# A change to a kernel

A Trainium2 kernel in Tile. Each change is traced through the code before it is run; then its result is given, and at the end why.

## The inputs

From the reference program:

~~~python
D_MODEL = 1024
BATCH = 1
SEQ = 512
DEPTH = 1
HEAD_DIM = 64
FOX_HEADS = 8
FOX_WIDTH = FOX_HEADS * HEAD_DIM
DIFF_HEADS = 4
DIFF_QK_WIDTH = DIFF_HEADS * 2 * HEAD_DIM
DIFF_V_DIM = 2 * HEAD_DIM
DIFF_V_WIDTH = DIFF_HEADS * DIFF_V_DIM
IN_WIDTH = 3 * FOX_WIDTH + FOX_HEADS + 2 * DIFF_QK_WIDTH + DIFF_V_WIDTH + 2 * D_MODEL
MEM_LEN = 256
CROSS_HEADS = 4
CROSS_WIDTH = CROSS_HEADS * HEAD_DIM
N_GROUPS = 4
EXPERTS_PER_GROUP = 8
N_EXPERTS = N_GROUPS * EXPERTS_PER_GROUP
TOP_K = 2
D_FF_EXPERT = 512
MOE_BLOCK = 256
Q_BLOCK = 128
ROPE_THETA = 10000.0
NORM_EPS = 1e-6
SUBLN_EPS = 1e-5
FGATE_BIAS_INIT = 3.0
kernel_name = 'hybrid_fox_diffattn_hmoe_block'
~~~

The reference program's inputs, by name, type and shape:

~~~text
x: float32 [1, 512, 1024]
mem: float32 [1, 256, 1024]
positions: int32 [1, 512]
g_mix: float32 [1, 1024]
w_in: float32 [1, 1024, 5128]
b_fgate: float32 [1, 8]
w_branch_a: float32 [1, 512, 1024]
w_branch_b: float32 [1, 512, 1024]
w_out: float32 [1, 1024, 1024]
lambda_q1: float32 [1, 64]
lambda_k1: float32 [1, 64]
lambda_q2: float32 [1, 64]
lambda_k2: float32 [1, 64]
g_diff_sub: float32 [1, 128]
g_cross: float32 [1, 1024]
g_mem: float32 [1, 1024]
w_cq: float32 [1, 1024, 256]
w_ckv: float32 [1, 1024, 512]
w_co: float32 [1, 256, 1024]
g_ffn: float32 [1, 1024]
w_group: float32 [1, 1024, 4]
b_group: float32 [1, 4]
w_expert: float32 [1, 1024, 32]
b_expert: float32 [1, 32]
w_exp_gate: float32 [1, 32, 1024, 512]
w_exp_up: float32 [1, 32, 1024, 512]
w_exp_down: float32 [1, 32, 512, 1024]
g_final: float32 [1024]
~~~

## The kernel

This version passes the check below. Parts that the changes do not touch are left out, as marked.

~~~python
import math
from contextlib import ExitStack
from fractions import Fraction
import concourse.bass as bass
import concourse.tile as tile
from concourse import mybir
from concourse.bass import ds
from concourse._compat import with_exitstack
F32 = mybir.dt.float32
F32R = mybir.dt.float32r
BF = mybir.dt.bfloat16
I32 = mybir.dt.int32
AF = mybir.ActivationFunctionType
OP = mybir.AluOpType
AX = mybir.AxisListType
P = 128
D = 1024
S = 512
NT = S // P
KD = D // P
MEM = 256
NE = 32
CAP = 64
QUAD = 4
NEG = -1.0e30
NPG = 18
# ... lines 27 to 33 stand in the diff
def tile_hybrid_block(
    ctx: ExitStack,
    tc: tile.TileContext,
    x, mem, w_branch_a, w_branch_b, w_out, g_mem, w_cq, w_ckv, w_co, x_t, w_inp, small_g, small_a, small_b, small_c, w_gu, w_dn, out,
):
    nc = tc.nc
    V, A, PE, G = nc.vector, nc.scalar, nc.tensor, nc.gpsimd
    cp = ctx.enter_context(tc.tile_pool(name="cp", bufs=1))
    pgp = ctx.enter_context(tc.tile_pool(name="pgp", bufs=NPG))
    ps = ctx.enter_context(tc.tile_pool(name="ps", bufs=1, space=bass.MemoryType.PSUM))
    ctx.enter_context(tc.manual_schedule())
    wstack, cstack = ExitStack(), ExitStack()
    c2 = cstack.enter_context(tc.tile_pool(name="c2", bufs=1, side="right"))
    c1 = wstack.enter_context(tc.tile_pool(name="c1", bufs=1))
    wk = wstack.enter_context(tc.tile_pool(name="wk", bufs=2))
    def page(shape, dt, name):
        return pgp.tile(list(shape), dt, name=name, tag="pg")
    bufs = {"w": 7, "pt": 5, "xn": 3, "tiny": 32, "ld": NLD}
    def work(shape, dt, name, tag="w"):
        return wk.tile(list(shape), dt, name=name, tag=tag, bufs=bufs[tag])
# ... lines 54 to 59 left out
    def bank(name, tag):
        return ps.tile([P, 512], F32, name=name, tag=tag, bufs={"a": 2, "s": 4, "y": 2}[tag])
# ... lines 62 to 64 left out
    X = [page([P, 2, D], F32, f"x{i}") for i in range(2)]
    def xt(t):
        return X[t // 2][:, t % 2]
# ... lines 68 to 77 left out
    pos_i = sma[:, 377:381].bitcast(I32)
    smc = cp.tile([P, 2 * KD], F32, name="smc")
    gfc, gfn = smc[:, 0:KD], smc[:, KD:2 * KD]
    smb = c2.tile([P, KD * 36 + 36], F32, name="smb")
# ... lines 82 to 84 left out
    XT = [page([P, 2, KD, P], F32, f"xT{i}") for i in range(2)]
# ... lines 86 to 90 left out
    class Stream:
        def __init__(self):
            self.spec, self.raw, self.hl = [], {}, {}
            self.loaded = self.done = self.next = 0
            self.lazy = False
            self.scale, self.new, self.land, self.ahead = {}, {}, {}, {}
# ... lines 97 to 99 left out
        def load(self, upto):
            while self.loaded < min(upto, 2 * len(self.spec), self.done + self.ahead.get(self.loaded // 2, NLD)):
                i, j = divmod(self.loaded, 2)
                src, k, n = self.spec[i]
                sl = slice(j * k // 2, (j + 1) * k // 2)
                if i in self.land:
                    if j == 0:
                        self.land[i] = page([P, k, n], F32, f"wr{i}")
# ... lines 108 to 112 left out
                if i in self.scale:
                    V.tensor_tensor(raw, raw, self.scale[i][:, sl, None].to_broadcast([P, k // 2, n]), op=OP.mult)
                self.loaded += 1
        def split(self, upto):
            while self.done < min(upto, 2 * len(self.spec)):
                i, j = divmod(self.done, 2)
                self.load(self.done + 1)
                _, k, n = self.spec[i]
                if j == 0:
                    self.hl[i] = [self.new.get((i, u), page)([P, k, n], F32R, f"w{u}{i}") for u in "hl"]
                hi, lo = self.hl[i]
                sl = slice(j * k // 2, (j + 1) * k // 2)
                n = k // 2 // 2 if self.done < 2 else k // 2
                for k0 in range(0, k // 2, n):
                    d = slice(sl.start + k0, sl.start + k0 + n)
                    split(hi[:, d], lo[:, d], self.raw[self.done][:, k0:k0 + n])
                self.done += 1
                self.load(self.done + 4)
        def use(self, i, j=0):
            self.split(2 * i + 1 + j)
# ... lines 133 to 135 left out
            return self.hl[i]
        def more(self):
            self.split(self.next)
    def split(hi, lo, src):
        A.activation(hi, src, AF.Copy)
        V.tensor_tensor(lo, src, hi.bitcast(F32), op=OP.subtract)
# ... lines 142 to 165 left out
    for i in range(2):
        nc.sync.dma_start(X[i], xv[:, 2 * i:2 * i + 2])
# ... lines 168 to 170 left out
    G.iota(jp, pattern=[[1, P]], base=0, channel_multiplier=-1, allow_small_or_imprecise_dtypes=True)
    identf = cp.tile([P, P], F32, name="identf")
    V.tensor_scalar(identf, jp, 0.0, None, op0=OP.is_equal)
    epsd = cp.tile([P, 1], F32, name="epsd")
# ... lines 175 to 177 left out
    onesb = c2.tile([P, P], BF, name="onesb")
    G.memset(onesb, 1.0)
    rT = c1.tile([P, NT], F32, name="rT")
    RT = c1.tile([P, S], F32, name="RT")
    def rsqrt(ss, n, inv_n, eps, name):
        v = tiny([P, n], name + "_v")
        G.tensor_scalar(v, ss, inv_n, eps, op0=OP.mult, op1=OP.add)
        y = tiny([P, n], name + "_y", I32)
        G.tensor_scalar(y, v.bitcast(I32), -0.5, float(0x5F3759DF), op0=OP.mult, op1=OP.add)
# ... lines 187 to 196 left out
    def newton(yf, v, name, y2=None):
        t = tiny([P, 1], f"{name}_t")
        V.scalar_tensor_tensor(t, yf, v, yf, op0=OP.mult, op1=OP.mult)
        V.tensor_scalar(t, t, -0.5, 1.5, op0=OP.mult, op1=OP.add)
        y2 = tiny([P, 1], f"{name}_z") if y2 is None else y2
        V.tensor_tensor(y2, yf, t, op=OP.mult)
        return y2
    def rms_stat(src, name, pool=False, out=None):
        junk = work([P, D], BF, name + "_j")
        ss = tiny([P, 1], name + "_ss")
        A.activation(junk, src, AF.Square, accum_out=ss)
        ln = tiny([P, 1], name + "_ln")
        A.activation(ln, ss, AF.Ln, scale=1.0 / D, bias=epsd)
        r0 = tiny([P, 1], name + "_r0")
        A.activation(r0, ln, AF.Exp, scale=-0.5)
# ... lines 212 to 217 left out
        G.tensor_tensor(t, r0, v, op=OP.mult)
        G.tensor_tensor(t, t, r0, op=OP.mult)
        G.tensor_scalar(t, t, -0.5, 1.5, op0=OP.mult, op1=OP.add)
        G.tensor_tensor(y, r0, t, op=OP.mult)
        return y
    def t4(dst, src, n=4):
        for j in range(n):
            PE.transpose(dst[:, j * P:(j + 1) * P], src[:, j * P:(j + 1) * P], identf)
    def mm3(o, lh, ll, rh, rl, first, last):
        PE.matmul(o, lh, rh, start=first, stop=False)
        PE.matmul(o, lh, rl, start=False, stop=False)
        PE.matmul(o, ll, rh, start=False, stop=last)
# ... lines 230 to 232 left out
    HH = [page([P, 4, S], F32R, f"hh{q}") for q in range(2)]
    HL = [page([P, 4, S], F32R, f"hl{q}") for q in range(2)]
    def hk(H, k, sl=slice(0, S)):
        return H[k // 4][:, k % 4, sl]
    fv = page([P, NT, 512], F32, "fv")
    def nat_unit(chunk, t, dst, d0, name, nt=1, tag="a"):
# ... lines 239 to 244 left out
        def evac():
            for i in range(nt):
                A.activation(dst[:, t + i, d0:d0 + 256], o[:, 256 * i:256 * i + 256], AF.Copy, scale=rT[:, t + i:t + i + 1])
# ... lines 248 to 254 left out
    def h_split(t, qs=(0, 1)):
        sl = slice(t * P, (t + 1) * P)
        for q in qs:
            split(HH[q][:, :, sl], HL[q][:, :, sl], xT(t, 4 * q, 4))
    def h_gain(t, k0=0, n=KD):
        v = xT(t, k0, n)
        V.tensor_tensor(v, v, gm[:, k0:k0 + n, None].to_broadcast([P, n, P]), op=OP.mult)
# ... lines 262 to 264 left out
    for i in range(14):
        PE.matmul(warm[:, 0:P], identf, identf, start=True, stop=True)
# ... lines 267 to 270 left out
    W.split(1)
    h_gain(0, 4, 4)
    h_split(0, (1,))
    W.split(2)
    evs = []
    for t in range(NT):
# ... lines 277 to 280 left out
        if t == 1:
            split(lg[:, :, 0:8], lg[:, :, 8:16], lg_r)
            W.split(3)
# ... lines 284 to 292 left out
    for k in range(KD):
        PE.matmul(pz[0:16, :], lg[:, k, :], hk(HH, k), start=(k == 0), stop=False)
        PE.matmul(pz[0:16, :], lg[:, k, :], hk(HL, k), start=False, stop=(k == KD - 1))
    pR = bank("pR", "y")
    for t in range(NT):
        PE.matmul(pR[:, t * P:(t + 1) * P], rT[:, t:t + 1].to_broadcast([P, P]), identf, start=True, stop=True)
# ... lines 299 to 301 left out
    zT = work([16, S], F32, "zT")
    V.tensor_tensor(zT, pz[0:16, :], RT[0:16], op=OP.mult)
    fqk = {}
    def fox_unit(c, w, j):
        if c not in fqk:
            fqk[c] = [page([P, 2, 2, S], F32R, f"fqk{c}{u}") for u in "hl"]
        h, l = (t[:, w, j] for t in fqk[c])
        sc = 0.125 if w == 0 else 1.0
        def evac(j, o):
            v = work([P, S], F32, f"fn{w}{c}{j}")
            V.tensor_tensor(v, o, RT, op=OP.mult)
            A.activation(h, v, AF.Copy, scale=sc)
            V.scalar_tensor_tensor(l, v, sc, h.bitcast(F32), op0=OP.mult, op1=OP.subtract)
# ... lines 315 to 317 left out
    for t in range(NT):
        PE.transpose(pzt[:, t * 16:t * 16 + 16], zT[:, t * P:(t + 1) * P], identf[0:16, 0:16])
# ... lines 320 to 322 left out
    V.tensor_tensor(zt, zv[:, :, 0:8], bf[:, None, :].to_broadcast([P, NT, 8]), op=OP.add)
# ... lines 324 to 330 left out
    A.activation(lna, ea, AF.Ln, bias=1.0)
    logf = work([P, NT, 8], F32, "logf")
    V.scalar_tensor_tensor(logf, zf, 0.0, lna, op0=OP.min, op1=OP.subtract)
    trif = c1.tile([P, P], F32, name="trif")
    V.tensor_scalar(trif, jp, 0.0, None, op0=OP.is_ge)
    identb = c1.tile([P, P], BF, name="identb")
    V.tensor_scalar(identb, jp, 0.0, None, op0=OP.is_equal)
    maskb = c1.tile([P, P], BF, name="maskb")
    V.tensor_scalar(maskb, jp, 0.0, NEG, op0=OP.is_gt, op1=OP.mult)
    ltb = c2.tile([P, P], BF, name="ltb")
    V.tensor_scalar(ltb, jp, 0.0, None, op0=OP.is_ge)
    cT = big("cT", (64, S), F32R)
    jm = c1.tile([64, 8], F32, name="jm")
    G.iota(jm, pattern=[[-1, 8]], base=0, channel_multiplier=1, allow_small_or_imprecise_dtypes=True)
    jm2 = c1.tile([64, 8], F32, name="jm2")
    V.tensor_scalar(jm2, jm, 0.0, -1.0, op0=OP.is_equal, op1=OP.mult)
    V.tensor_scalar(jm, jm, 32.0, -1.0, op0=OP.is_equal, op1=OP.mult)
    sel8 = c1.tile([64, 8], F32R, name="sel8")
    V.tensor_tensor(sel8, jm, jm2, op=OP.add)
# ... lines 350 to 352 left out
    for u in range(NT):
        PE.matmul(pc[:, 8 * u:32], onesf if u else trif, logf[:, 0:NT - u].rearrange("p t c -> p (t c)"),
# ... lines 355 to 360 left out
    for t in range(NT):
        PE.transpose(pct[0:8, t * P:(t + 1) * P], cq[:, t, :], identf)
    ev()
    A.activation(cT[0:8], pct[0:8, :], AF.Copy)
    V.tensor_tensor(cT[32:40], pct[0:8, :], cT[0:8].bitcast(F32), op=OP.subtract)
# ... lines 366 to 373 left out
    def rotary_angles():
        G.tensor_scalar(gcc, gcc, 0.125, None, op0=OP.mult)
        G.tensor_tensor(wr, wr, gfc[:, :, None].to_broadcast([P, KD, 36]), op=OP.mult)
        rot["sc"] = page([P, 16, P], F32, "rt")
# ... lines 378 to 380 left out
        G.tensor_tensor(ang, pf[:, :, None].to_broadcast([P, NT, 32]), invf[:, None, :].to_broadcast([P, NT, 32]),
# ... lines 382 to 386 left out
        G.tensor_scalar(k, ang, float(1 / turn), MAGIC, op0=OP.mult, op1=OP.add)
# ... lines 388 to 391 left out
        G.tensor_tensor(k, k, kh, op=OP.subtract)
        rest = turn
        for i in range(4):
            p = cut(float(rest), 11 if i < 3 else 24)
            rest -= Fraction(p)
            for part in (kh, k):
                G.tensor_scalar(kp, part, p, None, op0=OP.mult)
                G.tensor_tensor(ang, ang, kp, op=OP.subtract)
        rot["ang"] = ang
    def rotary_tables():
# ... lines 402 to 404 left out
        G.tensor_tensor(z2, hf, hf, op=OP.mult)
# ... lines 406 to 412 left out
        G.tensor_tensor(sp, sp, hf, op=OP.mult)
        cn = horner([(-1.0) ** i / math.factorial(2 * i) for i in range(8)], scratch(10))
        sn = scratch(7)
        G.tensor_tensor(sn, sp, cn, op=OP.mult)
        G.tensor_scalar(sn, sn, 2.0, None, op0=OP.mult)
        cs = scratch(8)
        G.tensor_tensor(cs, sp, sp, op=OP.mult)
        G.tensor_scalar(cs, cs, -2.0, 1.0, op0=OP.mult, op1=OP.add)
        for i, (src, nm) in enumerate(((cs, "c"), (sn, "s"))):
            d4 = rot["sc"][:, 12 * i:12 * i + 4].rearrange("p t (a b) -> p t a b", b=32)
            G.tensor_copy(d4, src[:, :, None, :].to_broadcast([P, NT, 4, 32]))
            rot["d4" + nm] = d4
    def rotary_spread():
        r = big("rot", (P, 2, S))
        for i, nm in enumerate("cs"):
# ... lines 428 to 433 left out
    def lam_calc():
# ... lines 435 to 443 left out
        V.scalar_tensor_tensor(lam, es[0], LAM0, es[1], op0=OP.add, op1=OP.subtract)
    YAH = page([P, 4, S], F32R, "yah")
    YAL = page([P, 4, S], F32R, "yal")
    def qk_mm(banks, rows, d, j, q0, n):
        for u, w in ((0, 0), (0, 1), (1, 0)):
            for o, r0 in zip(banks, rows):
                r = slice(r0, r0 + 64)
                PE.matmul(o[:, 0:n], d[u][r, 0, j, q0:q0 + P], d[w][r, 1, j, 0:n], start=(u + w == 0), stop=False)
    class Fox:
# ... lines 453 to 462 left out
        def scores(self):
            pr, b, n = self.pr, self.b, self.n
# ... lines 465 to 469 left out
        def soft(self):
            pr, b, n = self.pr, self.b, self.n
# ... lines 472 to 477 left out
            c2 = cq[:, b, 2 * pr:2 * pr + 2]
# ... lines 479 to 502 left out
        def av(self):
            pr, b = self.pr, self.b
# ... lines 505 to 516 left out
    late = []
# ... lines 518 to 543 left out
    class Diff:
# ... lines 545 to 555 left out
        def soft(self):
# ... lines 557 to 561 left out
            for i in range(4):
                V.tensor_reduce(mx[:, i:i + 1], self.banks[i][:, 0:n], axis=AX.X, op=OP.max)
                V.tensor_scalar(bi[:, i:i + 1], mx[:, i:i + 1], -0.125, None, op0=OP.mult)
                t = work([P, S], F32, f"T{g}{b}{i}")
                A.activation(t[:, 0:n], self.banks[i][:, 0:n], AF.Exp, bias=bi[:, i:i + 1], scale=0.125,
# ... lines 567 to 569 left out
        def combine(self):
# ... lines 571 to 575 left out
            for u in range(2):
                p1, p2 = self.p[2 * u], self.p[2 * u + 1]
                V.tensor_scalar(p2[:, 0:n], p2[:, 0:n], rl[:, 2 * u + 1:2 * u + 2], None, op0=OP.mult)
                V.scalar_tensor_tensor(p1[:, 0:n], p1[:, 0:n], ri[:, 2 * u:2 * u + 1], p2[:, 0:n],
                                       op0=OP.mult, op1=OP.subtract)
# ... lines 581 to 584 left out
        def copy(self):
            self.pt = []
            for i in range(2):
                r = half([P, S], F32, f"pd{self.g}{self.b}{i}")
                (V.tensor_copy if i == 0 else A.copy)(r[:, 0:self.n], self.tb[i][:, 0:self.n])
                self.pt.append(r)
        def av(self):
# ... lines 592 to 595 left out
            for u in range(2):
                h = 2 * g + u
                for j in range(b + 1):
                    PE.matmul(yo[:, b % 2, u], self.pt[u][:, j * P:(j + 1) * P], dv[:, j, h * P:(h + 1) * P],
# ... lines 600 to 609 left out
        def scale(self):
            yn = work([P, 4, P], F32, f"zn{self.g}{self.b}")
            V.tensor_tensor(yn, self.yo.rearrange("p t h d -> p (t h) d"),
                            self.r4[:, :, None].to_broadcast([P, 4, P]), op=OP.mult)
            self.yn = yn
        def finish(self):
            g, b = self.g, self.b
            pt = bank(f"tz{g}{b}", "a")
            for u in range(2):
                for hh in range(2):
                    PE.transpose(pt[:, (2 * hh + u) * P:(2 * hh + u + 1) * P], self.yn[:, 2 * u + hh, :], identf)
            ptv = pt.rearrange("p (h q) -> p h q", h=2)
            def evac():
                yh = YB["h"][:, 2 * g:2 * g + 2, (b - 1) * P:(b + 1) * P]
                yl = YB["l"][:, 2 * g:2 * g + 2, (b - 1) * P:(b + 1) * P]
                A.activation(yh, ptv, AF.Copy, scale=gs8)
                V.scalar_tensor_tensor(yl, ptv, gs8, yh.bitcast(F32), op0=OP.mult, op1=OP.subtract)
# ... lines 627 to 629 left out
    def mem_load():
        M["x"] = page([P, 2, D], F32, "mt")
        nc.sync.dma_start(M["x"], mem[0].rearrange("(t p) d -> p t d", p=P))
        M["g"] = gvec(g_mem, "gb_mem")
    def mem_stat():
        ss = tiny([P, 2], "nm_ss")
        for t in range(2):
            junk = work([P, D], BF, f"nm{t}_j")
# ... lines 638 to 642 left out
    def mem_trans(t):
        if t == 0:
            M["h"] = page([P, KD, MEM], F32R, "mth")
            M["l"] = page([P, KD, MEM], F32R, "mtl")
        sl = slice(t * P, (t + 1) * P)
        for q in range(2):
            pt = bank(f"tm{t}{q}", "s")
            t4(pt, M["xn", t][:, q * 512:(q + 1) * 512])
            split(M["h"][:, 4 * q:4 * q + 4, sl], M["l"][:, 4 * q:4 * q + 4, sl],
# ... lines 652 to 654 left out
    def kv_unit(i, j):
        if "k" not in M:
            M["k"] = page([P, 4, MEM], F32R, "kch")
            M["v"] = c2.tile([P, 2, MEM], F32, name="cv")
# ... lines 659 to 667 left out
        if i == 0:
            return lambda: split(M["k"][:, j], M["k"][:, 2 + j], o)
        return lambda: A.activation(M["v"][:, j], o, AF.Copy)
# ... lines 671 to 683 left out
    GT = {}
    def gate_unit(br_, c, j):
        key = (br_, c // 2)
        if key not in GT:
            GT[key] = page([P, 4, S], F32, f"g{br_}{c // 2}")
        d = GT[key][:, 2 * (c % 2) + j]
        def evac(j, o):
            V.tensor_tensor(d, o, RT, op=OP.mult)
            A.activation(d, d, AF.Tanh, scale=0.5)
        return t_unit((c_ga, c_gb)[br_][c], j, evac, f"w{br_}{c}")
    MH, ML = {}, {}
    def branch_unit(br_, c, j):
# ... lines 696 to 700 left out
        def evac():
            ga = GT[br_, c][:, j]
            V.scalar_tensor_tensor(ga, ga, 1.0, o, op0=OP.add, op1=OP.mult)
            if br_ == 0:
                return
            if not MH:
                for i in range(2):
                    MH[i] = page([P, KD, S // 2], F32R, f"mh{i}")
                    ML[i] = page([P, KD, S // 2], F32R, f"ml{i}")
            V.tensor_tensor(ga, ga, GT[0, c][:, j], op=OP.add)
            for i in range(2):
                sl = slice(i * S // 2, (i + 1) * S // 2)
                A.activation(MH[i][:, 4 * c + j], ga[:, sl], AF.Copy, scale=0.5)
                V.scalar_tensor_tensor(ML[i][:, 4 * c + j], ga[:, sl], 0.5, MH[i][:, 4 * c + j].bitcast(F32),
                                       op0=OP.mult, op1=OP.subtract)
# ... lines 716 to 758 left out
    W.scale[c_cq] = gcc
# ... lines 760 to 763 left out
    its = [Fox(pr, b) for pr in range(4) for b in range(NT)] + [Diff(g, b) for g in range(2) for b in range(NT)]
    def unit():
        ev = None
        while ev is None:
# ... lines 768 to 772 left out
    for n, it in enumerate(its):
        it.scores()
        it.soft()
        while late:
            late.pop(0)()
        fe = rows() if rows is not None else None
        ev = unit()
        if fe is not None:
            fe()
        fin2 = prev.av() if prev is not None else None
# ... lines 783 to 792 left out
        if n == 7:
            dv = page([P, NT, 512], F32, "dv")
        it.combine()
        if fin is not None and isinstance(done, Diff):
            done.scale()
        W.more()
        if isinstance(it, Diff):
            ev()
            while late:
                late.pop(0)()
# ... lines 803 to 812 left out
        if isinstance(it, Fox) and it.b == NT - 1 and it.pr < 3:
            Fox(it.pr + 1, 0).prep()
        if n == 15:
            YB["h"] = page([P, 4, S], F32R, "ybh")
            YB["l"] = page([P, 4, S], F32R, "ybl")
# ... lines 818 to 827 left out
    prev.scale()
# ... lines 829 to 831 left out
    while units:
        unit()()
        if len(units) == 4:
            X = [page([P, 2, D], F32, f"xr{i}") for i in range(2)]
            for i in range(2):
                nc.sync.dma_start(X[i], xv[:, 2 * i:2 * i + 2])
        if len(units) < 4:
            W.split(2 * c_wo[1] + 2 - len(units))
    A.preload_act_table_set("natural_log_exp_and_others")
    wstack.close()
    pg2 = ctx.enter_context(tc.tile_pool(name="pg2", reuse_waits="tile", bufs=NPG2))
    gq = ctx.enter_context(tc.tile_pool(name="gq", reuse_waits="tile", bufs=1))
    wk = wstack.enter_context(tc.tile_pool(name="wk2", reuse_waits="tile", bufs=2))
    bufs = {"w": 1, "tiny": 32, "q": 2, "qt": 1, "y": 1, "hT": 2, "R": NT}
# ... lines 846 to 848 left out
    def out_unit(t, c, *more):
        wh, wl = W.hl[c_wo[c]]
# ... lines 851 to 863 left out
    CX = {}
    def x_stat(t, name, pool=False):
        CX[name, t] = rms_stat(xt(t), f"{name}{t}", pool)
    def cross_trans(t):
        CX["h", t] = c = page2([P, 2, KD, P], F32R, f"chl{t}")
# ... lines 869 to 871 left out
        for q in range(2):
            split(c[:, 0, 4 * q:4 * q + 4], c[:, 1, 4 * q:4 * q + 4], pts[q].rearrange("p (a b) -> p a b", b=P))
    def cross_q(t):
        c = CX["h", t]
        wh, wl = W.hl[c_cq]
        o = bank(f"cq{t}", "a")[:, 0:256]
        gemm(o, KD, lambda k: c[:, 0, k], lambda k: c[:, 1, k], lambda k: wh[:, k, :], lambda k: wl[:, k, :])
        CX["q", t] = q = work([P, 256], F32, f"cqn{t}", "q")
        A.activation(q, o, AF.Copy, scale=CX["nc", t])
    def cross_qt(t):
        pt = bank(f"cqt{t}", "s")
        t4(pt, CX["q", t], 2)
        CX["qt", t] = q = work([P, 2, 2, P], F32R, f"cqT{t}", "qt")
        split(q[:, 0], q[:, 1], pt[:, 0:256].rearrange("p (a b) -> p a b", b=P))
    def cross_scores(t):
        CX["s", t] = banks = [bank(f"cs{t}{i}", "s") for i in range(2)]
        q, k = CX["qt", t], M["k"]
        for m in range(2):
            for u, w in ((0, 0), (0, 1), (1, 0)):
                for i in range(2):
                    r = slice(64 * i, 64 * i + 64)
                    PE.matmul(banks[i][:, m * MEM:(m + 1) * MEM], q[r, u, m], k[r, 2 * w + m], start=(m + u + w == 0),
                              stop=(u == 1), skip_group_check=True)
    def cross_soft(t):
        mx = tiny([P, 4], f"cmx{t}")
        CX["l", t] = ls = tiny([P, 4], f"cls{t}")
        CX["pp", t] = pp = page2([P, 2, 2, S], F32, f"cp{t}")
        CX["p", t] = p = [pp[:, 0, i].rearrange("p (m k) -> p m k", m=2) for i in range(2)]
        for i in range(2):
            b = CX["s", t][i]
            V.tensor_reduce(mx[:, 2 * i:2 * i + 2], b.rearrange("p (m k) -> p m k", m=2), axis=AX.X, op=OP.max,
# ... lines 903 to 906 left out
    def cross_scale(t):
        ri = tiny([P, 4], f"cri{t}")
        V.reciprocal(ri, CX["l", t])
        for i in range(2):
            p = CX["p", t][i]
            for m in range(2):
                V.tensor_scalar(p[:, m], p[:, m], ri[:, 2 * i + m:2 * i + m + 1], None, op0=OP.mult)
    def cross_ptrans(t):
        CX["pt", t] = r = []
        for i in range(2):
            b = bank(f"cpt{t}{i}", "s")
            t4(b, CX["p", t][i].rearrange("p m k -> p (m k)"))
            w = CX["pp", t][:, 1, i]
            (V.tensor_copy if i == 0 else A.copy)(w, b)
            r.append(w)
    def cross_av(t):
        yo = bank(f"cy{t}", "y")
        for m in range(2):
            for j in range(2):
                for i in range(2):
                    h = 2 * m + i
                    PE.matmul(yo[64 * i:64 * i + 64, m * P:m * P + P], M["v"][:, j, h * 64:h * 64 + 64],
                              CX["pt", t][i][:, (2 * m + j) * P:(2 * m + j + 1) * P], start=(m + j == 0), stop=(j == 1),
                              skip_group_check=True)
        CX["yT", t] = y = work([P, 2, 2, P], F32R, f"cyT{t}", "y")
        split(y[:, 0], y[:, 1], yo[:, 0:256].rearrange("p (a b) -> p a b", b=P))
    def cross_out(t):
        wh, wl = W.hl[c_co]
        y = CX["yT", t]
# ... lines 936 to 941 left out
    L = cp.tile([P, NT, 36], F32, name="L")
    def ffn_split(t):
        if t % 2 == 0:
            for u in "hl":
                CX[u, t // 2] = page([P, 2, D], F32R, f"hn{u}{t // 2}")
        h, l = CX["h", t // 2][:, t % 2], CX["l", t // 2][:, t % 2]
        r = CX["nf", t]
        A.activation(h, xt(t), AF.Copy, scale=r)
        V.scalar_tensor_tensor(l, xt(t), r, h.bitcast(F32), op0=OP.mult, op1=OP.subtract)
    def ffn_stat(t):
        x_stat(t, "nf", True)
    def x_trans(t):
        CX["hT", t] = hT = work([P, KD, P], F32, f"hT{t}", "hT")
# ... lines 955 to 958 left out
    def router(t):
        hT = CX["hT", t]
        o = bank(f"lg{t}", "y")
        for k in range(KD):
            PE.matmul(o[0:36, 0:P], wr[:, k], hT[:, k], start=(k == 0), stop=(k == KD - 1))
        lT = work([36, P], F32, f"lT{t}", "q")
        V.tensor_copy(lT, o[0:36, 0:P])
        CX["lT", t] = lT
    def router_t(t):
        o = bank(f"lgt{t}", "y")
        PE.transpose(o[:, 0:36], CX["lT", t], identf[0:36, 0:36])
        V.scalar_tensor_tensor(L[:, t], o[:, 0:36], CX["nf", t], br, op0=OP.mult, op1=OP.add)
    def iota(shape, pattern, base, mult, name, pool=cp):
        t = pool.tile(shape, F32, name=name)
        G.iota(t, pattern=pattern, base=base, channel_multiplier=mult, allow_small_or_imprecise_dtypes=True)
        return t
    down4 = iota([P, 4], [[-1, 4]], 8, 0, "down4", c2)
# ... lines 976 to 981 stand in the diff
    identr = cp.tile([NE, NE], BF, name="identr")
    G.tensor_copy(identr, identf[0:NE, 0:NE])
    Mb = c2.tile([P, NT, NE], BF, name="Mb")
    Wh = [cp.tile([P, NT, NE], F32, name=f"Wh{i}") for i in range(2)]
    mm_ = cp.tile([P, NT, 3], F32, name="mm_")
    def route(t):
        R = work([P, 4, NE + 4], F32, f"R{t}", "R")
        el, ec, pn, e2 = (R[:, i, 0:NE] for i in range(4))
        g1, gp = R[:, 0, NE:NE + 4], R[:, 1, NE:NE + 4]
        gi, k0, k1 = (R[:, 2, NE + i:NE + i + 1] for i in range(3))
        mg, m0, m1 = mm_[:, t, 2:3], mm_[:, t, 0:1], mm_[:, t, 1:2]
        def g8(v):
            return v.rearrange("p (g e) -> p g e", g=4)
        def masked(out, v, pen, m):
            return lambda: V.tensor_tensor_reduce(g8(out), g8(v), pen, 1.0, -3.4e38, OP.add, OP.max, m)
        def ranked(out, v, m, down):
            return lambda: V.scalar_tensor_tensor(out, v, m, down, op0=OP.is_equal, op1=OP.mult)
        def top(k, v):
            return lambda: V.tensor_reduce(k, v, axis=AX.X, op=OP.max)
        def compare(out, v, k, op, by=None):
            return lambda: V.tensor_scalar(out, v, k, by, op0=op, **({} if by is None else {"op1": OP.mult}))
        return [
            top(mg, L[:, t, 0:4]),
# ... lines 1005 to 1007 left out
            masked(el, L[:, t, 4:36], gp[:, :, None].to_broadcast([P, 4, 8]), m0),
            ranked(ec, el, m0, down32),
            top(k0, ec),
            compare(pn, ec, k0, OP.is_equal, -3.0e38),
            lambda: G.tensor_scalar(Wh[0][:, t], ec, k0, None, op0=OP.is_equal),
# ... lines 1013 to 1015 left out
            compare(Wh[1][:, t], pn, k1, OP.is_equal),
            lambda: V.tensor_tensor(Mb[:, t], Wh[0][:, t], Wh[1][:, t], op=OP.add),
# ... lines 1018 to 1023 left out
    rk = cp.tile([P, NT, NE], F32, name="rk")
    GQ, XG = {}, {}
    def ranks(t):
        if t == 0:
            CX["pr"] = bank("pr", "y")
        for u in range(t + 1):
            PE.matmul(CX["pr"][:, t * NE:(t + 1) * NE], ltb if u == t else onesb, Mb[:, u], start=(t == 0),
                      stop=(u == t), skip_group_check=True)
        V.tensor_tensor(rk[:, t], CX["pr"][:, t * NE:(t + 1) * NE], Mb[:, t], op=OP.mult)
    def onehot(q, t):
        if t == 0:
            GQ[q] = gq.tile([P, NT, QUAD, CAP], F32R, name="G", tag="G")
        V.tensor_tensor(GQ[q][:, t], rk[:, t, QUAD * q:QUAD * q + QUAD, None].to_broadcast([P, QUAD, CAP]),
                        slot_f[:, None, :].to_broadcast([P, QUAD, CAP]), op=OP.is_equal)
    def gather(q, kb, t, o, first):
        for u in "hl":
            PE.matmul(o, CX[u, t // 2][:, t % 2, kb * P:(kb + 1) * P], GQ[q][:, t].rearrange("p e s -> p (e s)"),
                      start=(first and u == "h"), stop=(t == NT - 1 and u == "l"), skip_group_check=True)
    def gather0(t, i):
        if t == 0 and i == 0:
            CX["g0"] = [bank(f"ga{i}", "s") for i in range(4)]
        o = CX["g0"][i].rearrange("p (j s) -> p j s", j=2)
        for j in range(2):
            gather(0, 2 * i + j, t, o[:, j], t + j == 0)
    class Experts:
# ... lines 1049 to 1051 left out
        def fetch(self, new, e, i):
# ... lines 1053 to 1056 left out
            src = w[e, i] if isinstance(e, int) else w[ds(e, 1), i].rearrange("o p n -> (o p) n")
            nc.sync.dma_start(t.rearrange("p a b f -> p (a b f)"), src)
            return t
        def load(self, new):
            while self.next in EARLY:
                self.next += 1
            if self.next < 6 * NE:
# ... lines 1064 to 1066 left out
        def one(self, n, new):
            p, r = divmod(n, 12)
            a, i = (r // 4, r % 4) if r < 8 else (r % 2, 4 + (r - 8) // 2)
            if n < 6 * NE - 4:
# ... lines 1071 to 1073 left out
            if n < 6 * NE - 1:
# ... lines 1075 to 1082 left out
        def used(self, *ns):
            for n in ns:
                if n != max(EARLY):
# ... lines 1086 to 1094 left out
    W.split(2 * c_cq + 2)
    for step in """T0 N0 U20 Q0 U21 K0 T1 N1 U30 U22 W Q1 S0 M0 K1 U23 U31 N2 T2 S1 P0 Q2 M1 U32 A0 U33 K2 T3 O0 N3 S2
# ... lines 1097 to 1100 left out
        z3.5 z3.6 o2 z3.7 z3.8 z3.9 g1.2 z3.10 z3.11 g2.0 z3.12 z3.13 g2.1 g2.3 r3 g2.2 o3""".split():
# ... lines 1102 to 1104 left out
        elif f == "E":
            EX.load(page)
        elif f == "W":
            W.split(2 * c_co + 2)
# ... lines 1109 to 1115 left out
        else:
            {"N": lambda t: x_stat(t, "nc"), "F": ffn_stat, "r": ranks, "o": lambda t: onehot(0, t), "X": x_trans, "T": cross_trans, "Q": cross_q, "K": cross_qt, "S": cross_scores, "P": cross_ptrans,
             "A": cross_av, "O": cross_out, "H": ffn_split, "R": router,
             "L": router_t}[f](t)
    for n in range(len(EX.pool), RING):
        EX.load(page2 if 10 <= n < 10 + NPG2 else page)
    pr = CX["pr"]
    for u in range(NT):
        PE.matmul(pr[:, NT * NE:NT * NE + NE], onesb, Mb[:, u], start=False, stop=(u == NT - 1),
                  skip_group_check=True)
    whl = cp.tile([P, NT, NE, 2], F32R, name="whl")
    cnti = cp.tile([1, NE + 1], I32, name="cnti")
    wstack.close()
    cstack.close()
    mk = ctx.enter_context(tc.tile_pool(name="mk", reuse_waits="tile", bufs=2))
    def mt(shape, name, dt=F32, bufs=2):
        return mk.tile(list(shape), dt, name=name, tag=name, bufs=bufs)
    for n, tag in EARLY.items():
        EX.pool[n] = lambda shape, dt, name, tag=tag: mt(shape, tag, dt, 1)
        EX.one(n, EX.pool[n])
    def weights():
        ge = mt([P, NT, 4], "ge", bufs=1)
        V.tensor_tensor(ge, L[:, :, 0:4], mm_[:, :, 2:3].to_broadcast([P, NT, 4]), op=OP.subtract)
        A.activation(ge, ge, AF.Exp)
        gw = mt([P, NT], "gw", bufs=1)
        V.tensor_reduce(gw, ge, axis=AX.X, op=OP.add)
        ex = mt([P, NT], "ex", bufs=1)
        V.tensor_tensor(ex, mm_[:, :, 1], mm_[:, :, 0], op=OP.subtract)
        A.activation(ex, ex, AF.Exp)
# ... lines 1145 to 1169 stand in the diff
            for t in range(NT):
                PE.matmul(o[:, 4 * i:4 * i + 4], GQ[q][:, t, 2 * i:2 * i + 2].rearrange("p e s -> p (e s)"),
                          whl[:, t, QUAD * q + 2 * i:QUAD * q + 2 * i + 2].rearrange("p e u -> p (e u)"),
                          start=(i + t == 0), stop=(t == NT - 1), skip_group_check=True)
        w = mt([P, 2], "ws")
        for a in range(2):
            r = slice(CAP * a, CAP * a + CAP)
            V.tensor_reduce(w[r], o[r, 0:8].rearrange("p (i a u) -> p i a u", a=2, u=2)[:, :, a], axis=AX.X, op=OP.add)
        WS[2 * q], WS[2 * q + 1] = w[:, 0:1], w[:, 1:2]
    def gate_up(gu, xg, w, i):
        for j in range(2):
            for f in range(2):
                PE.matmul(gu[64 * f:64 * f + 64, :], xg(2 * i + j), w[:, :, j, 256 * f:256 * f + 256],
                          start=(i + j == 0), stop=(i + j == 4))
    def silu_mul(gu, th, h):
        A.activation(th, gu[:, 0:256], AF.Tanh, scale=0.5)
# ... lines 1186 to 1188 left out
    def hidden_t(h, hT):
        pt = bank("pth", "s")
        t4(pt, h, 2)
        A.activation(hT.rearrange("p a b s -> p (a b s)"), pt[:, 0:256], AF.Copy, scale=0.5)
# ... lines 1193 to 1195 left out
    def down(hT, w, f, y, js=(0, 1)):
        for j in js:
            for a in range(len(hT)):
                PE.matmul(y[j][64 * a:64 * a + 64, :], hT[a][:, f % 2, f // 2], w(a, f)[:, j, f % 2],
                          start=(f == 0), stop=(f == 3))
    def down_out(y, ws, rows, y2=None, js=(0, 1)):
        y2 = y2 or mt([P, 2, 2, FF], "Y", F32R, 1)
        yh, yl = y2[:, 0], y2[:, 1]
        for j in js:
            A.activation(yh[rows, j], y[j][rows], AF.Copy, scale=ws)
            V.scalar_tensor_tensor(yl[rows, j], y[j][rows], ws, yh[rows, j].bitcast(F32), op0=OP.mult, op1=OP.subtract)
        return yh[rows], yl[rows]
    at = xt
    def combine(y, oh, t):
        banks = [bank(f"cb{j}", "s") for j in range(2)]
        for u in range(2):
            for j in range(2):
                PE.matmul(banks[j], oh[:, t * P:(t + 1) * P], y[u][:, j], start=(u == 0), stop=(u == 1))
        for j in range(2):
            sl = slice(512 * j, 512 * j + 512)
            xs = at(t)[:, sl]
            V.tensor_tensor(xs, banks[j], xs, op=OP.add)
    rkT = mA[0:NE, 3].bitcast(BF)
    def slots_t(p):
        o = bank("oh", "s")
        for a in range(2):
            PE.matmul(o[64 * a:64 * a + 64, :], identr[:, 2 * p + a:2 * p + a + 1].to_broadcast([NE, CAP]), rkT,
                      start=True, stop=True)
        oh = mt([P, S], "ohT", F32R, 1)
        V.tensor_scalar(oh, o, slot_p, None, op0=OP.is_equal)
        return oh
    def ranks_t():
        prt = bank("prt", "y")
        for t in range(NT):
            PE.transpose(prt[0:NE, t * P:(t + 1) * P], rk[:, t], identf)
# ... lines 1231 to 1240 stand in the diff
                    so = page([P, 1024], F32R, "oho")
                    oh = so[0:CAP, 256:768]
                    sb = mA[:, 2, 0:16]
                    rke, wse = sb[:, 0:NT], sb[0:CAP, 4:5]
# ... lines 1245 to 1251 stand in the diff
                            V.tensor_tensor(g, rke[:, :, None].to_broadcast([P, NT, CAP]),
                                            slot_f[:, None, :].to_broadcast([P, NT, CAP]), op=OP.is_equal)
                            xg = sa[:, 256:768].rearrange("p (k s) -> p k s", k=KD)
                            for kb in range(KD):
                                o = bank("gao", "s")[:, 0:CAP]
                                for t in range(NT):
                                    for u in "hl":
                                        PE.matmul(o, CX[u, t // 2][:, t % 2, kb * P:(kb + 1) * P], g[:, t],
                                                  start=(t == 0 and u == "h"), stop=(t == NT - 1 and u == "l"))
                                V.tensor_scalar(xg[:, kb], o, gfc[:, kb:kb + 1], None, op0=OP.mult)
                            ow = bank("wso", "s")
                            for t in range(NT):
                                PE.matmul(ow[0:CAP, 0:2], g[:, t], wte[:, t], start=(t == 0), stop=(t == NT - 1))
                            V.tensor_reduce(wse, ow[0:CAP, 0:2], axis=AX.X, op=OP.add)
                            po = bank("poh", "s")
                            for t in range(NT):
                                PE.transpose(po[0:CAP, t * P:(t + 1) * P], g[:, t].bitcast(F32), identf)
                            V.tensor_copy(oh, po[0:CAP, :])
                            gu = bank("guo", "y")
                            for i in range(4):
                                gate_up(gu, lambda k: xg[:, k], pages[i], i)
                            hT = [hidden_t(silu_mul(gu, sa[:, 768:1024], sa[:, 768:1024]), slot4(sa[:, 256:512]))]
                            y = [bank(f"ydo{j}", "y") for j in range(2)]
                            for f in range(4):
                                down(hT, lambda a, f: pages[4 + f // 2], f, y)
                            y = down_out(y, wse, slice(0, CAP))
                            for t in range(NT):
                                combine(y, oh, t)
    xb = {}
    def x_bank(t):
        xb[t] = b = bank(f"xb{t}", "assy"[t])
        PE.matmul(b, identf, at(t)[:, 512:], start=True, stop=False)
# ... lines 1284 to 1291 stand in the diff
            for j in range(2):
                gather_out(0, 2 * i + j, CX["g0"][i][:, 256 * j:256 * j + 256])
    gfin = []
    def gain_rows():
        dg = page([P, KD, P], F32, "dg")
        ones = mA[:, 4, 0:P]
        G.memset(ones, 1.0)
        V.tensor_tensor(dg, identf[:, None, :].to_broadcast([P, KD, P]), gfn[:, :, None].to_broadcast([P, KD, P]),
                        op=OP.mult)
        gfin.append(gq.tile([P, D], F32, name="gfin", tag="G"))
        for j in range(2):
            o = bank(f"gf{j}", "s")
            PE.matmul(o, ones, dg[:, 4 * j:4 * j + 4].rearrange("p a b -> p (a b)"), start=True, stop=True)
            A.activation(gfin[0][:, 512 * j:512 * j + 512], o, AF.Copy)
    prev = None
    for p in range(NE // 2):
        q, qi = divmod(p, 2)
        more = q + 1 < NE // QUAD
        final = not more and qi == 1
        h = []
        for a in range(2):
            e = 2 * p + a
            sl = slice((2 * qi + a) * CAP, (2 * qi + a + 1) * CAP)
            gu = bank(f"gu{e}", "a")
            for i in range(4):
                if e == 0:
                    first_rows(i)
                gate_up(gu, lambda k: XG[q][:, k, sl], EX.pages[e, i], i)
                EX.used(12 * p + 4 * a + i)
                if e == NE - 1 and i == 0:
                    overflow()
# ... lines 1323 to 1328 stand in the diff
            if a == 0 and final:
                gain_rows()
                for t in range(NT):
                    combine(*prev, t)
        hT = [hidden_t(h[0], slot4(mA[:, 1]))]
        if p == 0:
# ... lines 1335 to 1345 stand in the diff
                combine(*prev, t)
            if t == 1:
# ... lines 1348 to 1353 stand in the diff
            break
        for f in range(4):
            down(hT, lambda a, f: EX.pages[2 * p + a, 4 + f // 2], f, y)
            if f % 2 == 1:
                EX.used(12 * p + 8 + f // 2 * 2, 12 * p + 9 + f // 2 * 2)
        prev = (down_out(y, WS[p], slice(0, P)), oh)
    A.preload_act_table_set("natural_log_exp_and_others")
    ov = out[0].rearrange("(t p) d -> p t d", p=P)
    junk, junk2 = (page([P, 512], BF, f"junk{i}") for i in range(2))
    st = mt([P, NT, 8], "st", bufs=1)
    y2 = mt([P, 2, 2, FF], "Y", F32R, 1)
    def down_half(j, fs=range(4)):
        for f in fs:
            down(hT, lambda a, f: EX.pages[2 * p + a, 4 + f // 2], f, y, (j,))
    def rows(o, t, j, first):
        for u in range(2):
            PE.matmul(o, oh[:, t * P:(t + 1) * P], y2[:, u, j], start=first and u == 0, stop=(u == 1))
# ... lines 1371 to 1374 left out
        V.tensor_tensor(xs, b, xs, op=OP.add)
# ... lines 1376 to 1385 left out
    def last(t):
# ... lines 1387 to 1390 left out
        A.activation(junk, xb[t], AF.Square, accum_out=s1)
        A.activation(ln, s1, AF.Ln, scale=1.0 / D, bias=q)
        A.activation(r0, ln, AF.Exp, scale=-0.5)
    def factor(t):
        s1, q, _, r0, v, w, r = (st[:, t, i:i + 1] for i in range(1, 8))
# ... lines 1396 to 1401 left out
    def norm(t):
        r = st[:, t, 7:8]
        xo = page([P, D], F32, "xo")
        if t == 0:
            V.tensor_scalar(xo[:, 0:512], at(t)[:, 0:512], r, None, op0=OP.mult)
        else:
            A.activation(xo[:, 0:512], at(t)[:, 0:512], AF.Copy, scale=r)
# ... lines 1409 to 1451 left out
def kernel(**inputs):
# ... lines 1453 to 1462 left out
    w2 = _np.concatenate([w[:, :1536], w[:, 1544:]], axis=1)
# ... lines 1464 to 1470 left out
    pos = cols(given["positions"].reshape(-1).astype(_np.int32)).copy().view(_np.float32)
# ... lines 1472 to 1474 left out
    small += [tiles(w[:, 1536:1544]), cols(given["g_diff_sub"]), pos, _np.zeros((P, 28), _np.float32)]
    given["small_g"] = cols(given["g_mix"])
    given["small_a"] = _np.concatenate(small, axis=1)
    given["small_b"] = _np.concatenate([tiles(_np.concatenate([given["w_group"][0], given["w_expert"][0]], axis=1)),
                                        rows(given["b_group"]), rows(given["b_expert"])], axis=1)
    given["small_c"] = _np.concatenate([cols(given["g_ffn"]), cols(given["g_final"])], axis=1)
    gate, up, down = (_np.asarray(inputs[n])[0] for n in ("w_exp_gate", "w_exp_up", "w_exp_down"))
    gu = _np.stack([w.reshape(NE, 4, 2, P, FF) for w in (gate, up)], axis=2)
    given["w_gu"] = gu.transpose(0, 1, 4, 2, 3, 5).reshape(NE, 4, P, 4 * FF)
    given["w_dn"] = down.reshape(NE, 2, 2, P, 2, FF).transpose(0, 1, 3, 4, 2, 5).reshape(NE, 2, P, 4 * FF)
# ... lines 1485 to 1488 left out
    for i, (shape, dtype) in enumerate(_OUTS):
# ... lines 1490 to 1496 left out
~~~

## The check

Each version is built for the chip and then run in the instruction-level simulator with its race detector on. The run must end, and the outputs must be finite and agree with the reference within bounds. A version can fail by a data race, a semaphore race, a deadlock, NaN or inf, wrong values, a read of memory that it has not written, or a refusal by the build. The simulator fills memory that was never written with NaN and refuses most reads of bytes that still belong to an earlier tile. Tile gives a tile its slot at its first write; tiles of one tag take their slots in the order in which the code first writes them, while other ready work may be reordered; a deadlock over slots is found when the kernel is built.

## Change 1, to the kernel above

~~~diff
--- before.py
+++ after.py
@@ -27,7 +27,9 @@
 NLD = 3
 NPG2 = 4
 RING = 15
-EARLY = {10: "Z", 11: "Y"}
+EARLY = {11: "Y"}
+COLS = 384
+RUNS = ((4, 14), (14, 22), (22, 32))
 FF = 512
 LAM0 = 0.8 - 0.6 * math.exp(-0.0)
 @with_exitstack
@@ -976,6 +978,7 @@
     down32 = iota([P, NE], [[-1, NE]], 64, 0, "down32", c2)
     slot_f = iota([P, CAP], [[1, CAP]], 1, 0, "slot_f")
     slot_p = iota([P, 1], [[0, 1]], 1, 1, "slot_p")
+    col_f = iota([P, COLS], [[1, COLS]], 1, 0, "col_f")
     ge64 = c2.tile([P, 1], F32, name="ge64")
     G.tensor_scalar(ge64, slot_p, 64.5, -64.0, op0=OP.is_gt, op1=OP.mult)
     G.tensor_tensor(slot_p, slot_p, ge64, op=OP.add)
@@ -1145,25 +1148,79 @@
         V.scalar_tensor_tensor(gw, ex, 1.0, gw, op0=OP.add, op1=OP.mult)
         V.reciprocal(gw, gw)
         V.tensor_tensor(ex, gw, ex, op=OP.mult)
-        for o, w in zip(Wh, (gw, ex)):
-            V.tensor_tensor(o, o, w[:, :, None].to_broadcast([P, NT, NE]), op=OP.mult)
-        V.tensor_tensor(Wh[0], Wh[0], Wh[1], op=OP.add)
-        split(whl[:, :, :, 0], whl[:, :, :, 1], Wh[0])
-        cnt = mt([1, NE + 1], "cnt", F32, 1)
-        V.tensor_copy(cnt[:, 0:NE], pr[0:1, NT * NE:NT * NE + NE])
-        V.tensor_reduce(cnt[:, NE:NE + 1], pr[0:1, NT * NE:NT * NE + NE], axis=AX.X, op=OP.max)
-        V.tensor_copy(cnti, cnt)
+        ws = [mt([P, NT, NE], f"we{i}", bufs=1) for i in range(2)]
+        for v, o, w in zip(ws, Wh, (gw, ex)):
+            V.tensor_tensor(v, o, w[:, :, None].to_broadcast([P, NT, NE]), op=OP.mult)
+        V.tensor_tensor(ws[0], ws[0], ws[1], op=OP.add)
+        split(whl[:, :, :, 0], whl[:, :, :, 1], ws[0])
     WS = {}
     mA = mt([P, 5, 256], "A", F32, 1)
     def gather_out(q, kb, o):
         if kb == 0:
-            XG[q] = XG[q - 1] if q else page([P, KD, QUAD * CAP], F32, "xg")
+            XG[q] = page([P, KD, QUAD * CAP], F32, "xg")
         A.activation(XG[q][:, kb], o, AF.Copy, scale=gfc[:, kb:kb + 1])
-    def gather_all(q, kb):
-        o = bank(f"ga{kb}", "s")[:, 0:QUAD * CAP]
+    off = mt([P, NE], "off", bufs=1)
+    offi = mt([1, NE], "offi", I32, 1)
+    pos = mt([P, 2, NT], "pos", bufs=1)
+    CG = {}
+    def places():
+        a, b, n = (mt([P, NE], f"pl{i}", bufs=1) for i in range(3))
+        V.tensor_copy(n, pr[:, NT * NE:NT * NE + NE])
+        V.tensor_copy(a, n)
+        d = 1
+        while d < max(j - i for i, j in RUNS):
+            V.tensor_copy(b, a)
+            for i, j in RUNS:
+                if j - i > d:
+                    V.tensor_tensor(b[:, i + d:j], a[:, i + d:j], a[:, i:j - d], op=OP.add)
+            a, b = b, a
+            d *= 2
+        V.tensor_tensor(off, a, n, op=OP.subtract)
+        V.memset(off[:, 0:QUAD], 0.0)
+        V.tensor_scalar(a, off, float(COLS - CAP), None, op0=OP.min)
+        V.tensor_copy(offi, a[0:1])
+        V.tensor_tensor(b, off, a, op=OP.subtract)
+        for r, (i, j) in enumerate(RUNS):
+            V.tensor_scalar(off[:, i:j], off[:, i:j], 2048.0 * (r + 1), None, op0=OP.add)
+        z = mt([P, NT, NE], "plz", bufs=1)
+        zz = mt([P, NT, NE], "plzz", bufs=1)
+        V.tensor_tensor(z, rk, off[:, None, :].to_broadcast([P, NT, NE]), op=OP.add)
+        for i in range(2):
+            V.tensor_tensor(zz, Wh[i], z, op=OP.mult)
+            V.tensor_reduce(pos[:, i], zz, axis=AX.X, op=OP.add)
+        V.tensor_tensor(zz, Mb, b[:, None, :].to_broadcast([P, NT, NE]), op=OP.mult)
+        V.tensor_tensor(rk, rk, zz, op=OP.add)
+        V.tensor_tensor(n, n, b, op=OP.add)
+        cnt = mt([1, NE + 1], "cnt", F32, 1)
+        V.tensor_copy(cnt[:, 0:NE], n[0:1])
+        V.tensor_reduce(cnt[:, NE:NE + 1], n[0:1], axis=AX.X, op=OP.max)
+        V.tensor_copy(cnti, cnt)
+    def run_onehot(r, t):
+        if t == 0:
+            CX["G", r] = mt([P, NT, COLS], "Gr", F32R, 1)
+            CX["p", r] = p = mt([P, 2, NT], "pr", bufs=1)
+            V.tensor_scalar(p, pos, -2048.0 * (r + 1), None, op0=OP.add)
+        p, g = CX["p", r], CX["G", r][:, t]
+        V.tensor_scalar(g, col_f, p[:, 0, t:t + 1], None, op0=OP.is_equal)
+        V.scalar_tensor_tensor(g, col_f, p[:, 1, t:t + 1], g.bitcast(F32), op0=OP.is_equal, op1=OP.add)
+    def run_gather(r, kb):
+        if kb == 0:
+            CG[0] = mt([P, KD, COLS], "CG", bufs=1)
+        o = bank(f"ga{kb}", "s")[:, 0:COLS]
         for t in range(NT):
-            gather(q, kb, t, o, t == 0)
-        gather_out(q, kb, o)
+            for u in "hl":
+                PE.matmul(o, CX[u, t // 2][:, t % 2, kb * P:(kb + 1) * P], CX["G", r][:, t],
+                          start=(t == 0 and u == "h"), stop=(t == NT - 1 and u == "l"))
+        A.activation(CG[0][:, kb], o, AF.Copy, scale=gfc[:, kb:kb + 1])
+    def windows(p):
+        q, qi = divmod(p, 2)
+        XG[q] = XG[0]
+        for a in range(2):
+            w = nc.values_load(offi[0:1, 2 * p + a:2 * p + a + 1], engines=[mybir.EngineType.Activation], min_val=0,
+                               max_val=COLS - CAP,
+                               skip_runtime_bounds_check_because="sums of counts, bounded by a minimum above")
+            s0 = (2 * qi + a) * CAP
+            A.activation(XG[0][:, :, s0:s0 + CAP], CG[0][:, :, ds(w, CAP)], AF.Copy)
     def slot_weights(q):
         o = bank("ws", "s")
         for i in range(2):
@@ -1231,10 +1288,10 @@
         A.activation(rkT, prt[0:NE, :], AF.Copy)
     def overflow():
         spare = NPG2 - sum(EX.pool[n] is page2 for n in range(6 * NE - 8, 6 * NE))
-        mreg = nc.values_load(cnti[0:1, NE:NE + 1], min_val=0, max_val=S)
+        mreg = nc.values_load(cnti[0:1, NE:NE + 1], min_val=0, max_val=2 * S)
         with tc.If(mreg > CAP):
             with tc.For_i(0, NE, 1) as e:
-                ce = nc.values_load(cnti[0:1, ds(e, 1)], min_val=0, max_val=S)
+                ce = nc.values_load(cnti[0:1, ds(e, 1)], min_val=0, max_val=2 * S)
                 with tc.If(ce > CAP):
                     pages = [EX.fetch(page2 if i < spare else page, e, i) for i in range(6)]
                     sa = page([P, 1024], F32, "sa")
@@ -1245,7 +1302,7 @@
                     V.tensor_copy(rke, rk[:, :, ds(e, 1)].rearrange("p t o -> p (t o)"))
                     wte = so[:, 768:776].rearrange("p (t u) -> p t u", u=2)
                     V.tensor_copy(wte, whl[:, :, ds(e, 1)].rearrange("p t o u -> p t (o u)"))
-                    for c in range(1, S // CAP):
+                    for c in range(1, 2 * S // CAP):
                         with tc.If(ce > c * CAP):
                             V.tensor_scalar(rke, rke, -float(CAP), None, op0=OP.add)
                             g = so[:, 0:256].rearrange("p (t s) -> p t s", t=NT)
@@ -1284,8 +1341,6 @@
     def first_rows(i):
         if i == 0:
             gather0(NT - 1, 0)
-        if i == 1:
-            ranks_t()
         if i < 3:
             gather0(NT - 1, i + 1)
         for i in [0, 1] if i == 0 else [i + 1] if i < 3 else []:
@@ -1323,6 +1378,11 @@
             if e == 0:
                 weights()
             h.append(silu_mul(gu, mA[:, 4 * a], mA[:, 4 * a]))
+            if e == 0:
+                places()
+            if a == 0 and p in (0, 5, 9):
+                for t in range(NT):
+                    run_onehot((0, 5, 9).index(p), t)
             if a == 0 and more and qi == 0 and p > 0:
                 for t in range(NT):
                     onehot(q + 1, t)
@@ -1335,11 +1395,13 @@
             slot_weights(0)
             for t in range(NT):
                 onehot(1, t)
+            ranks_t()
         late = more and qi == 1
+        run = {i // 2 - 1: r for r, (i, _) in enumerate(RUNS)}.get(p)
         for t in range(NT):
-            if late:
+            if run is not None:
                 for kb in (2 * t, 2 * t + 1):
-                    gather_all(q + 1, kb)
+                    run_gather(run, kb)
             if final and t < 3:
                 x_bank(t)
             elif prev is not None and not final:
@@ -1348,6 +1410,8 @@
                 hT.append(hidden_t(h[1], slot4(mA[:, 2])))
         if late:
             slot_weights(q + 1)
+        if 1 <= p < NE // 2 - 1:
+            windows(p + 1)
         oh = slots_t(p)
         y = [bank(f"yd{j}", "y") for j in range(2)]
         if final:
~~~

### Trace

1. Hunks in order.
- Constants: `EARLY` loses key 10 (tag "Z"). `COLS = 384` and `RUNS` are new.
- `col_f`: a new `cp` tile, 1536 B per partition.
- `weights`: scales into new `we0`/`we1` instead of `Wh`. The `cnt`/`cnti` writes leave it.
- `gather_out`: takes a page. `gather_all` is removed.
- New functions: `places`, `run_onehot`, `run_gather`, `windows`, with mk tiles `off`, `offi`, `pos`, `pl0..2`, `plz`, `plzz`, `Gr`, `pr`, `CG`.
- `overflow`: bounds become `2 * S`.
- `ranks_t`: moves from `first_rows(1)` to the end of the `p == 0` block.
- Main loop: `places` at e=0, one-hots at p=0, 5, 9, gathers at p=1, 6, 10, `windows(p + 1)` for p=1..14.

2. Scan in `places`. The longest run is 10, so d=1, 2, 4, 8 gives four swaps and `a` returns to its own tile. Run 14..22 has length 8, so d=8 skips it. `off = a - n` is an exclusive prefix within each run, and experts 0..3 get 0. `n` comes from `pr[:, NT * NE:...]`; the all-ones `onesb` stationary puts each count on every partition. Correct.

3. Does the clamp lose tokens? `a = min(off, 320)` and `b = off - a`. The window starts at a, so a token sits at slot rank + b. `rk` and the counts both receive b, so tokens past slot 64 satisfy `ce > CAP` and take the overflow path. The last column is 320 + 64 = 384. Foreign columns inside a window get weight 0, because `slot_weights` and `slots_t` compare `rk`. n + b cannot exceed 1024, and `range(1, 16)` covers 1024. Closed.

4. Run separation. `pos` carries 2048*(r+1), and rank + off is at most 1024. Another run gives p above 2048 or at most -1024; quad 0 gives at most 512 - 2048. None equals a column 1..384. All are exact integers in fp32.

5. Loop trips. p=0: one-hots for run 0 follow `places`. p=1: `run_gather(0, 0..7)`, then `windows(2)` for experts 4 and 5. p=5: `windows(6)`, experts 12 and 13. p=6: run 1 refills `CG`, then `windows(7)`, experts 14 and 15. p=10: run 2, then `windows(11)`, expert 22. p=14: `windows(15)`. Each writes the half of `XG[0]` that pair p is not reading. Closed.

6. `ranks_t` now follows `places`, so `rkT` holds shifted ranks. `slots_t(0)` comes later. bf16 rounding above 256 cannot produce a value of 64 or less. The "y" banks: `pr` has its last read in `places`, then `prt`, `yd0`, `yd1` follow. Closed.

7. Ring after the loss of "Z". Loaded pages are 0..10 and 12..15, fifteen in all, if `used(n)` reloads with `pool[n]` (that body is left out). On that reading page2 holds 10, 12, 13 and 14. Index 191 goes back by fifteens to 26, then to 10, so it is a page2; 184..190 are pages. `spare` = 3, and overflow needs 3 + 2 = 5 pages. Of 18, X takes 2, hn takes 4 and xg 1, leaving 11; 185..190 hold 6, so 5 are free. It just fits.

8. Operands. `run_gather` writes 384 fp32 columns, within one 2 KiB bank, and its first matmul has `start`; the Trainium skill's page on PSUM limits an output to 512 columns and asks for that flag. Vector ops in `places` read at most one PSUM tensor. `windows` reads SBUF with a register offset bounded by 320. Every new writer precedes its reader by name: `offi` before `values_load`, `Gr` before its matmuls.

9. Is each source of `places` still allocated? `rk`, `Wh` and `mm_` are `cp` tiles. However, `Mb = c2.tile([P, NT, NE], BF, name="Mb")`, and c2 belongs to `cstack`. Before `mk` opens, `cstack.close()` runs. Formerly the last reader of `Mb` was `PE.matmul(pr[...], onesb, Mb[:, u], ...)`, ahead of the close. Now `V.tensor_tensor(zz, Mb, b[:, None, :]...)` reads it at e=0, after the close. No hunk moves `Mb` to `cp`.

10. Could that read still find its bytes? It depends on whether mk reaches c2's end of memory. In bytes: pages 18 * 8192 = 147456, page2 32768, G 4096, together 184320. Printed `cp`: identf 512, L 576, Wh 1024, rk 512, whl 1024, slot_f 256, small tiles about 316, col_f 1536, total about 5756. mk: Y 8192, A 5120, CG 12288, Gr 6144, ohT 2048, we 1024, plz and plzz 1024, the rest about 1076, total about 36916. The sum is about 226992.

11. Against which limit? The Trainium skill's SBUF page gives 224 KiB active (229376 B), with about 208 KiB (212992 B) usable after the descriptor scratch. On a left-out line the kernel sets `dynamic_dma_scratch_size=1024`, so only 1024 B of scratch are withheld here and about 228200 B are usable. About 1200 B remain, less any `cp` tiles on left-out lines and padding. It fits on the printed tiles alone, with almost no margin.

12. c2 was opened with `side="right"`, and `Mb` is among its late tiles, a few KiB from the end. mk therefore covers that area. By first writes the covering tile looks like the late `CG`, written at p=1 after `places` has read `Mb`, so stale data at the read is not certain. The use of a tile whose pool has been closed is certain.

13. Weighing. The arithmetic, banks and windows hold. The fault met first is static: an operand from a released pool, and next to it a space total within 1 KiB of the limit. Both would appear while the kernel is built. Should the builder tolerate the late access, the release of `Mb` waiting for a reader after the close could show as a slot deadlock, or the kernel could run correctly. The forecast is a refusal by the build over the read of `Mb` after `cstack.close()`.

Verdict before the run: the build refuses it (chance of passing: 24 in 100).

### Result

The version deadlocked.

~~~text
DeadlockException: Deadlock detected!
  line 1556, in kernel: with _tile.TileContext(nc) as tc:
~~~

## Trying a fix

Step 9 found it: `places` reads `Mb` after `cstack.close()`. The printed `DeadlockException` names no tile, only line 1556, the `TileContext`; likely an `mk` tile written before that read lies on `Mb` and waits for its release. The repair must drop the read; `rk` already marks chosen entries.

~~~diff
--- before.py
+++ after.py
@@ -1189,5 +1189,5 @@
             V.tensor_tensor(zz, Wh[i], z, op=OP.mult)
             V.tensor_reduce(pos[:, i], zz, axis=AX.X, op=OP.add)
-        V.tensor_tensor(zz, Mb, b[:, None, :].to_broadcast([P, NT, NE]), op=OP.mult)
+        V.scalar_tensor_tensor(zz, rk, 0.0, b[:, None, :].to_broadcast([P, NT, NE]), op0=OP.is_gt, op1=OP.mult)
         V.tensor_tensor(rk, rk, zz, op=OP.add)
         V.tensor_tensor(n, n, b, op=OP.add)
~~~

`rk` is an inclusive rank times `Mb`, so it is at least 1 where an expert was chosen and 0 elsewhere; `is_gt` 0 gives the same mask from `cp`, with no byte added. `Mb` then has its last reader before the close, as formerly. What remains is a hidden second fault: the page count of `overflow`, exactly 18 of 18 on an assumed ring, and the tight space. Passing is more likely than not. Chance of passing: 66 in 100.

The patched version passed the check.

The run confirms that dropping the read of `Mb` ends the deadlock; the patched version was not run on a chip. The patch cures the fault and gives up no overlap and no part of the change. "The repair must drop the read" is too strong: keeping `Mb` in `cp`, at 256 B per partition, would be another place to mend, though its fit rests on left-out lines. Which tile lay on `Mb` stays unproven, and the 18 pages rest on left-out lines.

## Why change 1 failed

The rule that decides the case comes from Tile: a tile's release depends on all its accessors, and of overlapping tiles each later one waits, at its first write, for the last use of those written earlier on its bytes. `mk` is opened with `reuse_waits="tile"` after the close. The deadlock fits a tile of `mk` on those bytes, written ahead of the new reader: it would wait for a reader that is itself reached only behind values in `mk` tiles such as `b`.

Before the change the last reader of `Mb` was the `pr` matmul, ahead of the close, so no wait on its bytes reached past it.

On a chip. The build stops while the instructions are being ordered, so no program exists and nothing reaches a chip.

The trace in hindsight. Step 9 found the right line and step 13 drew the wrong consequence. It forecast "a refusal by the build over the read of `Mb`", though no printed line or rule makes the builder check an operand for that. A release waits for every accessor, and step 13 named "a slot deadlock" only as an alternative.

Step 12 picked `CG` as the covering tile, reasoning from the order of first writes, and asked only about stale data. It did not ask which `mk` tile, written before the reader, would wait for `Mb`. `CG` is first written after that read, so it would only wait for the read and could not close the cycle.

The near-limit space total in steps 11 and 13 is no fault: the patched version keeps all those tiles and builds. In step 5, `windows(11)` loads experts 22 and 23, not only 22.

To carry over. When a change adds a later read of a tile, compare that read with the close of the tile's pool. If a later pool reuses the space, look for a tile there that must be written before the new reader, since it may wait for that reader.
